# A change to a kernel

A Trainium2 kernel in raw Bass for eight cores. Each change is traced through the code before it is run; then its result is given, and at the end why.

## The inputs

From the reference program:

~~~python
D_MODEL = 1024
BATCH = 1
SEQ = 512
DEPTH = 1
MEM_LEN = 256
HEAD_DIM = 64
N_FOX_HEADS = (D_MODEL // 2) // HEAD_DIM
N_MOBA_HEADS = (D_MODEL // 2) // HEAD_DIM
FOX_WIDTH = N_FOX_HEADS * HEAD_DIM
MOBA_WIDTH = N_MOBA_HEADS * HEAD_DIM
MIX_WIDTH = FOX_WIDTH + MOBA_WIDTH
IN_COLS = 3 * FOX_WIDTH + N_FOX_HEADS + 3 * MOBA_WIDTH
FOX_Q_BLOCK = 128
MOBA_BLOCK = 256
MOBA_TOP_K = 3
MOBA_Q_BLOCK = 32
N_CROSS_HEADS = 4
CROSS_HEAD_DIM = D_MODEL // N_CROSS_HEADS
D_FF = 128 * (-(-(8 * D_MODEL // 3) // 128))
CONV_WIDTH = 3
EPS = 1e-6
kernel_name = "hymba_fox_moba_convffn_layer"
_drawn_inputs = setup_inputs
def setup_inputs(seed: int = 0) -> dict:
    key = jax.random.key(seed)
    ks = jax.random.split(key, 24)
    f32 = jnp.float32
    nrm = lambda k, shape, s: jax.random.normal(k, shape, f32) * s
    gain = lambda k, shape: 1.0 + 0.02 * jax.random.normal(k, shape, f32)
    L = DEPTH
    return {
        "x": jax.random.normal(ks[0], (BATCH, SEQ, D_MODEL), f32),
        "mem": jax.random.normal(ks[1], (BATCH, MEM_LEN, D_MODEL), f32),
        "g_mix": gain(ks[2], (L, D_MODEL)),
        "w_in": nrm(ks[3], (L, D_MODEL, IN_COLS), D_MODEL ** -0.5),
        "b_forget": 3.0 + 0.5 * jax.random.normal(ks[4], (L, N_FOX_HEADS), f32),
        "g_fox": gain(ks[5], (L, FOX_WIDTH)),
        "g_moba": gain(ks[6], (L, MOBA_WIDTH)),
        "w_out": nrm(ks[7], (L, MIX_WIDTH, D_MODEL), MIX_WIDTH ** -0.5),
        "g_cross": gain(ks[8], (L, D_MODEL)),
        "g_mem": gain(ks[9], (L, D_MODEL)),
        "w_q_mem": nrm(ks[10], (L, D_MODEL, D_MODEL), D_MODEL ** -0.5),
        "w_kv_mem": nrm(ks[11], (L, D_MODEL, 2 * D_MODEL), D_MODEL ** -0.5),
        "w_o_mem": nrm(ks[12], (L, D_MODEL, D_MODEL), D_MODEL ** -0.5),
        "g_ffn": gain(ks[13], (L, D_MODEL)),
        "w_up": nrm(ks[14], (L, D_MODEL, 2 * D_FF), D_MODEL ** -0.5),
        "conv_w": nrm(ks[15], (L, CONV_WIDTH, D_FF), CONV_WIDTH ** -0.5),
        "conv_b": nrm(ks[16], (L, D_FF), 0.02),
        "w_down": nrm(ks[17], (L, D_FF, D_MODEL), D_FF ** -0.5),
        "g_final": gain(ks[18], (D_MODEL,)),
    }
def setup_inputs(seed=0):
    import zlib
    import numpy as np
    out = dict(_drawn_inputs(seed))
    spreads = {}
    factors = {'g_fox': 5.136,
     'g_moba': 5.024,
     'g_cross': 8.0,
     'g_mem': 8.0,
     'g_ffn': 4.792,
     'conv_b': 7.341,
     'g_final': 2.907}
    for name, (base, spread) in spreads.items():
        noise = np.random.default_rng([zlib.crc32(name.encode()), seed]).standard_normal(out[name].shape)
        drawn = base * np.exp(spread * noise) if base else spread * noise
        out[name] = __import__('jax').numpy.asarray(drawn.astype(out[name].dtype))
    for name, factor in factors.items():
        out[name] = (out[name] * factor).astype(out[name].dtype)
    return out
~~~

## The kernel

This version passes the check below. Parts that the changes do not touch are left out, as marked.

~~~python
from contextlib import ExitStack, contextmanager
import numpy as np
import concourse.bass as bass
from concourse import mybir
F32 = mybir.dt.float32
F32R = mybir.dt.float32r
I32 = mybir.dt.int32
ALU = mybir.AluOpType
ACT = mybir.ActivationFunctionType
AX_X = mybir.AxisListType.X
P = 128
NCORES = 8
EPS = 1e-6
BIG = 1.0e30
FLT_MAX = 3.0e38
SEQ, D, MEM = 512, 1024, 256
HD = 64
NH = 8
GW = NH * HD
FF = 2816
TAPS = 3
NX, XD = 4, 256
OWN = SEQ // NCORES
CARRY = TAPS - 1
TOK = OWN + CARRY
KT, NT, MT, FT = D // P, SEQ // P, MEM // P, FF // P
NPAIR = GW // P
CH = 1024
NBLK = 6
LAST_F = FF - 512 * (NBLK - 1)
W_IN = 12
MEMK0 = 2 * W_IN
MEMV0 = MEMK0 + KT
WO0 = MEMV0 + 2
MEMV1 = WO0 + 8
WQ0 = MEMV1 + 2
MEMV2 = WQ0 + 8
XO0 = MEMV2 + 4
UP0 = XO0 + 8
DN0 = UP0 + 8 * (NBLK - 1) + 4
NW = DN0 + FT
KQ_ORDER = [[("K", 0), ("K", 1), ("K", 2)] + [("Q", j) for j in range(KT // 2)] + [("K", 3)],
            [("K", p) for p in range(NPAIR)] + [("Q", j) for j in range(KT // 2)]]
def kq_chunk(kind, g, i):
    return W_IN * g + KQ_ORDER[g].index((kind, i))
XO_ORDER = [(j, half) for j in range(NX - 2) for half in range(2)] + \
           [(j, half) for half in range(2) for j in (NX - 2, NX - 1)]
DN_J = FT // 2
DN_ORDER = [(j, half) for j in range(DN_J - 2) for half in range(2)] + \
           [(j, half) for half in range(2) for j in (DN_J - 2, DN_J - 1)]
DN_END = [(DN_J - 1, half) for half in range(2)]
def memv_chunk(c):
    return (MEMV0, MEMV1, MEMV2, MEMV2 + 2)[c]
CUT_CHUNKS = sorted({kq_chunk("K", g, p) for g in range(2) for p in range(NPAIR)} |
                    {W_IN * g + 8 + i for g in range(2) for i in range(4)} | set(range(MEMK0, MEMV0)) |
                    {memv_chunk(c) + i for c in range(4) for i in range(2)} |
                    {UP0 + 8 * b + kk for b in range(NBLK) for kk in range(4)})
DIRECT = set(range(NW)) - set(CUT_CHUNKS)
USE_ORDER = list(range(MEMV0)) + list(range(WO0, WO0 + 8)) + [MEMV0, MEMV0 + 1] + list(range(WQ0, WQ0 + 8)) + \
            [MEMV1, MEMV1 + 1] + list(range(MEMV2, MEMV2 + 2)) + list(range(XO0, XO0 + 4)) + \
            [MEMV2 + 2, MEMV2 + 3] + list(range(XO0 + 4, NW))
USED = [USE_ORDER.index(c) + 1 for c in range(NW)]
def ring_order():
    k3 = kq_chunk("K", 0, 3)
    order = [("xT", 0), ("w", 0)] + [("xT", i) for i in range(1, 4)] + \
            [("w", 1), ("xs", 0), ("xs", 1), ("w", 2), ("xs", 2), ("xs", 3), ("w", 3), ("w", 4), ("w", k3)]
    for c in [c for c in range(5, NW) if c != k3]:
        order += {W_IN + 2: [("ms", 0)], W_IN + 3: [("ms", 1)], W_IN + 4: [("mT", 0)], W_IN + 5: [("mT", 1)]}.get(c, [])
        order.append(("w", c))
    return order
RING = ring_order()
NRING = len(RING)
RPOS = {e: r for r, e in enumerate(RING)}
CUT = [e[0] in ("xT", "mT") or e[0] == "w" and e[1] not in DIRECT for e in RING]
HALVED = (("xT", 0), ("w", 0), ("xT", 1))
def pieces(e):
    return 2 if e[0] == "xT" or e == ("w", 0) else 1
SPLITS = [sum(cut * pieces(e) for e, cut in zip(RING[:r + 1], CUT)) for r in range(NRING)]
SPLITS[0] = SPLITS[1] = SPLITS[2]
ROUNDS = SPLITS
X_PIECE = [1, 3, 4, 5] + [SPLITS[RPOS[("xT", k // 2)]] - 1 + k % 2 for k in range(4, KT)]
W0_PIECE = [2, 6]
SQUARED = [sum(e[0] in ("xs", "ms") for e in RING[:r + 1]) for r in range(NRING)]
RAW = 8
HL = 4
OPENING = {("w", MEMV0 + 1): ("X", 2), ("w", WO0 + 1): ("T", 2), ("w", WO0 + 3): ("K", 4), ("w", WQ0 + 2): ("H", 8),
           ("w", MEMV2 + 2): ("V", 2), ("w", XO0 + 4): ("S", 1), ("w", UP0 + 4): ("G", 2), ("w", UP0 + 8): ("F", 2),
           ("w", UP0 + 16): ("M", 4)}
SLOT_KIND = ["R"] * RAW + [kind for kind, n in OPENING.values() for _ in range(n)]
SLOTS = len(SLOT_KIND)
FIRST_OF = {kind: e for e, (kind, _) in OPENING.items()}
def free_after(e):
    if e[0] != "w":
        return -1
    return USED[e[1]] + 0.5 if e[1] in DIRECT else USED[e[1]] - 3
def ring_slots():
    slots, uses, before = [], [], []
    free, last = {s: s - 2 * RAW for s in range(RAW)}, {}
    n = RAW
    for r, e in enumerate(RING):
        for s in range(n, n + OPENING.get(e, ("", 0))[1]):
            free[s], n = -1, s + 1
        s = min(free, key=lambda s: (free[s], s)) if r >= RPOS[("w", W_IN)] else r % RAW
        before.append(last.get(s))
        last[s] = r
        slots.append(s)
        uses.append(slots.count(s))
        free[s] = free_after(e)
        if SLOT_KIND[s] == "T":
            del free[s]
    return slots, uses, before
SLOT, USE, BEFORE = ring_slots()
def cut_slots():
    slots, last = {}, {}
    for i, c in enumerate(CUT_CHUNKS):
        slots[c] = i % HL
        last[c] = CUT_CHUNKS[i - HL] if i >= HL else None
    return slots, last
CUT_SLOT, CUT_BEFORE = cut_slots()
UNITS = []
for _g in range(2):
    UNITS += [("K", _g, p) for p in range(NPAIR)] + [("V", _g, 0, 0)]
    UNITS += [("V", _g, 0, i) for i in range(1, NT)] + [("V", _g, 1, i) for i in range(NT)]
UNITS += [("MK", m) for m in range(KT)]
UNITS += [("MV", c, i) for c in range(4) for i in range(MT)]
UPOS = {u: n for n, u in enumerate(UNITS)}
HI_UNITS = [sum(u[0] in ("K", "MK") for u in UNITS[:n + 1]) for n in range(len(UNITS))]
K_UNITS = [sum(u[0] in ("K", "MK") for u in UNITS[:n + 1]) for n in range(len(UNITS))]
def next_cut(c):
    return next((n for n in CUT_BEFORE if CUT_BEFORE[n] == c), None)
def last_chunk(u):
    if u[0] == "K":
        return kq_chunk(*u)
    if u[0] == "V" and u[3] == NT - 1:
        return W_IN * u[1] + 8 + 2 * u[2] + 1
    if u[0] == "MK":
        return MEMK0 + u[1]
    if u[0] == "MV" and u[2] == MT - 1:
        return memv_chunk(u[1]) + 1
    return None
PLAIN = [sum(last_chunk(u) is None for u in UNITS[:n + 1]) for n in range(len(UNITS))]
def first_steps():
    pe, ew, late = [], [], []
    seen = RPOS[("w", 2)]
    def cut_chunk(c):
        nonlocal seen
        for r in range(seen + 1, RPOS[("w", c)] + 1):
            if RING[r][0] != "w":
                ew.append(RING[r])
            elif RING[r][1] not in DIRECT:
                ew.append(("W", RING[r][1]))
        seen = max(seen, RPOS[("w", c)])
    def cut_after(c):
        n = next_cut(c)
        if n is not None and n < MEMV1:
            cut_chunk(n)
    def unit(u, chunks=()):
        pe.append(u)
        ew.append(u)
        for c in chunks:
            cut_after(c)
        if u[0] in ("K", "MK"):
            ew.append((u[0] + "L",) + u[1:])
        ew.extend(late)
        late.clear()
    def attend(*steps):
        for s in steps:
            pe.append(s)
            ew.append(s)
            if s[0] == "S":
                ew.append(("N", s[1]))
            if s[0] == "Y":
                late.append(("YS", s[1]))
    def group(g, tail):
        c0 = W_IN * g
        S, T, Y = (lambda t: ("S", 5 * g + t)), (lambda t: ("T", 5 * g + t)), (lambda p: ("Y", NPAIR * g + p))
        if g == 0:
            pe.extend([("K", 0, 1), ("K", 0, 2), ("RX",)] + [("Q", 0, j) for j in range(KT // 2)])
            ew.extend([("RX",), ("K", 0, 0), ("K", 0, 1), ("KL", 0, 0), ("KL", 0, 1)])
            cut_chunk(kq_chunk("K", 0, 3))
            ew.append(("K", 0, 2))
            cut_chunk(W_IN - 4)
            ew.append(("KL", 0, 2))
            cut_chunk(W_IN - 3)
            ew.extend([("C0",), ("QS", 0), ("C1",)])
            unit(("K", 0, 3))
        else:
            for p in range(NPAIR):
                if p >= 2:
                    cut_after(c0 + p)
                unit(("K", g, p))
                if p < len(tail):
                    attend(*tail[p])
                cut_after(c0 + p)
                if p == 2:
                    ew.append(("MN",))
            ew.append(("MS",))
            pe.extend([("Q", g, j) for j in range(KT // 2)])
            cut_after(c0 + 4)
            ew.append(("QS", g))
        ew.append(("QT", g))
        if g:
            cut_after(c0 + 5)
        unit(("V", g, 0, 0))
        if g == 0:
            ew.extend([("C2",), ("C3",)])
        steps = [[S(0)], [S(1)], [T(0), S(2)], [T(1)], [Y(0), S(3)], [T(2)], [T(3), S(4)], [Y(1), T(4)], [Y(2)], [Y(3)]]
        if g == 0:
            steps.insert(0, [])
        for n in range(2 * NT - 1):
            c, i = divmod(n + 1, NT)
            unit(("V", g, c, i), (c0 + 8 + 2 * c, c0 + 9 + 2 * c) if i == NT - 1 else ())
            if (g, n) == (1, 1):
                pe.append(("RM",))
                ew.append(("RM",))
            attend(*steps.pop(0))
            if (g, n) == (0, 0):
                cut_chunk(W_IN - 2)
                cut_chunk(W_IN - 1)
        return steps
    tail = group(1, group(0, []))
    tail = [[tail[0][0]], [tail[0][1]], tail[1], [], tail[2]]
    for m in range(KT):
        unit(("MK", m))
        if m < len(tail):
            attend(*tail[m])
        cut_after(MEMK0 + m)
        if m == KT - 1:
            pe.append(("YN",))
            ew.append(("YN",))
    return pe, ew
def hymba_layer(nc, stream, own, own_t, small, const, g_final, out):
    with ExitStack() as ctx:
        def sb(name, shape, dt=F32):
            return ctx.enter_context(nc.sbuf_tensor(name, shape, dt))
        def sem(name):
            return ctx.enter_context(nc.semaphore(name))
        bank = [ctx.enter_context(nc.psum_tensor(f"bank{b}", [P, 512], F32)) for b in range(8)]
        PJ, SC, PT, YB = bank[0:3], bank[3:5], bank[5:7], bank[7]
        @contextmanager
        def in_turn():
            with ExitStack() as turn_ctx:
                yield lambda name, shape, dt=F32: turn_ctx.enter_context(nc.sbuf_tensor(name, shape, dt))
        raw = sb("raw", [P, 6, CH])
        w_h, w_l = sb("w_h", [P, HL, CH], F32R), sb("w_l", [P, HL, CH], F32R)
        vec = sb("vec", [P, 193])
        cst = sb("cst", [P, 665 + OWN])
        ident = cst[:, 0:P]
        pos, pos_c, keep, ones = cst[:, 128:129], cst[:, 129:130], cst[:, 130:131], cst[:, 136:137]
        h = sb("h", [P, D])
        h_t = sb("h_t", [P, KT, TOK])
        xot = sb("xot", [P, KT, TOK])
        qx_h, qx_l = sb("qx_h", [P, KT, TOK], F32R), sb("qx_l", [P, KT, TOK], F32R)
        y_f = sb("y_f", [P, KT, TOK])
        sq = sb("sq", [P, KT, TOK])
        ones_row = y_f[0:NH, :, :].rearrange("p k t -> p (k t)")[:, 0:SEQ]
        y_sq, y_acc = sq[:, 0, :], sq[:, 1:3, :]
        ones_all = sb("ones_all", [P, P])
        r_q = sb("r_q", [P, TOK])
        nmax = sb("nmax", [P, 4])
        CLOW, CPACK = 32, 48
        ZLOW = 32
        def carried(t, d, hh):
            return t[d, :, 2 * hh:2 * hh + 2]
        def carried_low(t, d, hh):
            return t[d, :, CLOW + 2 * hh:CLOW + 2 * hh + 2]
        def carried_of(t, p):
            return t[:, :, :].rearrange("p a b -> p (a b)")[:, CPACK * p:CPACK * (p + 1)]
        k_s = sb("k_s", [P, 2, SEQ])
        r_spread = k_s[:, 0, :]
        lg = sb("lg", [P, 2, SEQ])
        with ExitStack() as early:
            wf = early.enter_context(nc.sbuf_tensor("wf", [P, KT, ZLOW + NH], F32R))
        pr = sb("pr", [P, 2, SEQ])
        prx = lg[:, :, :].rearrange("p a b -> p (a b)")
        fz = [lg[0:NH, 0, :], lg[0:NH, 1, :], pr[0:NH, 0, :], pr[0:NH, 1, :]]
        minima, sums, inv_s = sb("minima", [P, 16]), sb("sums", [P, 16]), sb("inv_s", [P, 16])
        S_X, S_MEM, S_H1, S_H2, S_FIN = range(5)
        ss, ms, mh, rm = (sb(n, [P, 5, 8]) for n in ("ss", "ms", "mh", "rm"))
        NEWTON = 3
        rs = sb("rs", [P, 5, NEWTON + 1, 8])
        halves = sb("halves", [P, 3])
        r_x, r_g, r_dup = sb("r_x", [P, 1]), sb("r_g", [P, 1]), sb("r_dup", [P, 1])
        with in_turn() as sbt:
            q_f = sbt("q_f", [P, NPAIR, TOK])
            q_h, q_l = sbt("q_h", [P, NPAIR, P], F32R), sbt("q_l", [P, NPAIR, P], F32R)
            qc = sbt("qc", [P, NPAIR, CPACK + 4], F32R)
            c_hl = sbt("c_hl", [P, SEQ], F32R)
            s_low = sbt("s_low", [16, SEQ])
            f_mask, dist = sbt("f_mask", [P, SEQ]), sbt("dist", [P, SEQ])
            fc_mask, mc_bias = sbt("fc_mask", [16, SEQ]), sbt("mc_bias", [16, SEQ])
            m_bias = sbt("m_bias", [P, 2, SEQ])
            pt = sbt("pt", [P, 2, NT, 2 * TOK])
            pc = sbt("pc", [P, NT, 16])
        more_h = sb("more_h", [P, 8, CH])
        with in_turn() as sbt:
            sel = sbt("sel", [P, 528 + CPACK - 16], F32R)
            r_row = sbt("r_row", [P, SEQ + MEM])
        with in_turn() as sbt:
            xp_f = sbt("xp_f", [P, 2 * NX, TOK])
        with in_turn() as sbt:
            gf = sbt("gf", [P, D])[0:OWN, :]
        sb("past_r_row", [P, 1328])
# ... lines 304 to 331 left out
        V_MIX, V_MEM, V_Y, V_CROSS, V_FFN, V_CW, V_CB, V_B, V_WF = 0, 8, 16, 24, 32, 40, 106, 128, 129
        def col(k):
            return vec[:, k:k + 1]
# ... lines 335 to 373 left out
        PE_STEPS, EW_STEPS = first_steps()
        FINAL = (slice(0, 512), slice(512, 768), slice(768, D))
        def flat(t):
            return t[:, :, :].rearrange("p a b -> p (a b)")
        def cut_slot(c):
            return w_h[:, CUT_SLOT[c], :], w_l[:, CUT_SLOT[c], :]
        def w_view(c, kind):
            n = {"F": P, "V": 256, "T": 512}[kind]
            return tuple(w.rearrange("p (k n) -> p k n", n=n) for w in cut_slot(c))
        def unit_done(eng, s):
            c = last_chunk(s)
            if c is None:
                eng.wait_ge(pj_done, PLAIN[UPOS[s]])
            else:
                eng.wait_ge(used, USED[c])
        def chunk_ready(eng, c):
            if c in DIRECT:
                entry_landed(eng, RPOS[("w", c)])
            else:
                eng.wait_ge(split, SPLITS[RPOS[("w", c)]])
        def entry(r):
            s = SLOT[r]
            views = [raw[:, n, :] for n in range(6)] + [more[:, n, :] for n in (6, 7)] + \
                    [more_x[:, n, :] for n in range(2)] + [more_t[:, n, :] for n in range(2)] + \
                    [more[:, n, :] for n in range(4)] + [more_h[:, n, :] for n in range(8)] + \
                    [more[:, n, :] for n in (4, 5)] + [flat(k_s)] + [more_f[:, n, :] for n in (0, 2, 1, 3)] + \
                    [more_m[:, n, :] for n in range(4)]
            return views[s]
        def entry_landed(eng, r):
            eng.wait_ge(landed[SLOT[r]], 16 * USE[r])
        def round_w(act, c):
            r = RPOS[("w", c)]
            entry_landed(act, r)
            if CUT_BEFORE[c] is not None:
                act.wait_ge(used, USED[CUT_BEFORE[c]])
            nc.scalar.activation(cut_slot(c)[0], entry(r), ACT.Copy).then_inc(rounded, 1)
        def cut_w(dve, c):
            r = RPOS[("w", c)]
            dve.wait_ge(rounded, ROUNDS[r])
            o_h, o_l = cut_slot(c)
            nc.vector.tensor_tensor(o_l, entry(r), o_h.bitcast(F32), ALU.subtract).then_inc(split, 1)
        def inv_rms(dve, s, sums_in, rows, n, width, base=None):
            done = 0
            cols = [slice(e, e + 1) for e in range(n)] if n <= 2 else [slice(0, n)]
            def done_step(per_column):
                nonlocal done
                done += per_column * len(cols)
                dve.wait_ge(rms[s], done)
            for e in cols:
                x = sums_in[:, e]
                if base is None:
                    nc.vector.tensor_scalar(ms[0:rows, s, e], x, 1.0 / width, EPS, ALU.mult, ALU.add)\
                      .then_inc(rms[s], 1)
                    nc.vector.tensor_scalar(mh[0:rows, s, e], x, -0.5 / width, -0.5 * EPS, ALU.mult, ALU.add)\
                      .then_inc(rms[s], 1)
                else:
                    nc.vector.scalar_tensor_tensor(out=ms[0:rows, s, e], in0=x, scalar=1.0 / width, in1=base[0],
                                                   op0=ALU.mult, op1=ALU.add).then_inc(rms[s], 1)
                    nc.vector.scalar_tensor_tensor(out=mh[0:rows, s, e], in0=x, scalar=-0.5 / width, in1=base[1],
                                                   op0=ALU.mult, op1=ALU.add).then_inc(rms[s], 1)
            done_step(2)
            for e in cols:
                nc.vector.tensor_scalar(rs[0:rows, s, 0, e].bitcast(I32), ms[0:rows, s, e].bitcast(I32), -0.5,
                                        float(0x5f3759df), ALU.mult, ALU.add).then_inc(rms[s], 1)
            done_step(1)
# ... lines 439 to 454 left out
        RMS_DONE = 3 + 2 * NEWTON
# ... lines 456 to 473 left out
        def over(r, n):
            return r.unsqueeze(1).to_broadcast([P, n, r.shape[-1]])
        def tiles(b, n, w):
            return b[:, 0:n * w].rearrange("p (f t) -> p f t", t=w)
        def half_of(t, half):
            return t[:, 4 * half:4 * half + 4, :]
        def gains(at, half):
            return vec[:, at + 4 * half:at + 4 * half + 4].unsqueeze(2).to_broadcast([P, 4, TOK])
        def rinv(s, e, rows=P):
            return rs[0:rows, s, NEWTON, e:e + 1]
        block = ctx.enter_context(nc.Block())
        @block.sync
        def _(sp):
            sp.dma_start(vec[:, :], small).then_inc(vec_landed, 16)
            for r in range(NRING):
                if BEFORE[r] is not None:
                    if RING[BEFORE[r]][0] in ("xs", "ms"):
                        sp.wait_ge(squared, SQUARED[BEFORE[r]])
                    elif CUT[BEFORE[r]]:
                        sp.wait_ge(split, SPLITS[BEFORE[r]])
                    else:
                        sp.wait_ge(used, USED[RING[BEFORE[r]][1]])
                if RING[r] == FIRST_OF["X"]:
                    sp.wait_ge(used, MEMK0)
# ... lines 498 to 507 left out
                if RING[r] == FIRST_OF["M"]:
                    sp.wait_ge(used, USED[MEMV2 + 3])
                if RING[r] == FIRST_OF["G"]:
                    sp.wait_ge(xs_done, 1)
# ... lines 512 to 518 left out
                else:
                    sp.dma_start(entry(r), stream[r]).then_inc(landed[SLOT[r]], 16)
                if RING[r] == ("xs", 2):
                    sp.dma_start(h[0:TOK, :], own).then_inc(own_landed, 16)
                if RING[r] == ("xs", 3):
                    sp.dma_start(h_t[:, :, :], own_t).then_inc(ownt_landed, 16)
                    sp.dma_start(cst[:, :], const).then_inc(const_landed, 16)
# ... lines 526 to 552 left out
            def slope_bias(p):
                if p >= 2:
                    pool.wait_ge(lg_done, 5 + p)
                nc.gpsimd.tensor_scalar(m_bias[:, p % 2, :], dist[:, :], cst[:, 131 + p:132 + p], None, ALU.mult)\
                  .then_inc(mb_ready, 1)
            slope_bias(0)
            slope_bias(1)
            def put_carried(g, p):
                n = NPAIR * g + p
                pool.wait_ge(pt_put, 5 * g + 1)
                if n >= 2:
                    pool.wait_ge(y_done, n - 1)
                for hh in range(2):
                    nc.gpsimd.tensor_copy(pt[:, n % 2, :, TOK * hh + OWN:TOK * (hh + 1)],
                                          pc[:, :, 4 * p + 2 * hh:4 * p + 2 * hh + 2]).then_inc(pc_put, 1)
            def square_y(n):
                g, p = divmod(n, NPAIR)
                pool.wait_ge(y_out, n + 1)
                if p >= 2:
                    pool.wait_ge(y_summed, (NPAIR - 1) * g + p - 1)
                nc.gpsimd.tensor_tensor(y_acc[:, g, :] if p == 0 else y_sq, y_f[:, n, :], y_f[:, n, :],
                                        ALU.mult).then_inc(y_squared, 1)
                if p == 0:
                    return
                pool.wait_ge(y_squared, n + 1)
                nc.gpsimd.tensor_tensor(y_acc[:, g, :], y_acc[:, g, :], y_sq, ALU.add).then_inc(y_summed, 1)
# ... lines 579 to 595 left out
        def _(act):
# ... lines 597 to 600 left out
            def round_xt(i):
                r = RPOS[("xT", i)]
                for j in range(2):
                    k = 2 * i + j
                    if j == 0 and RING[r] in HALVED:
                        act.wait_ge(half_landed[r], 16)
                    else:
                        entry_landed(act, r)
                    nc.scalar.activation(x_h[:, k, :], entry(r)[:, j * SEQ:(j + 1) * SEQ], ACT.Copy,
                                         scale=col(V_MIX + k)).then_inc(rounded, 1)
                    if k in (0, 3):
                        round_w0(k // 3)
            def round_w0(n):
                if n:
                    entry_landed(act, 1)
                else:
                    act.wait_ge(half_landed[1], 16)
                part_ = slice(512 * n, 512 * (n + 1))
                nc.scalar.activation(cut_slot(0)[0][:, part_], entry(1)[:, part_], ACT.Copy).then_inc(rounded, 1)
            def square_rows(name, i):
                r = RPOS[(name, i)]
                entry_landed(act, r)
                s = S_X if name == "xs" else S_MEM
                if (name, i) == ("xs", 0):
                    act.wait_ge(cleared, 1)
                nc.scalar.activation(entry(r), entry(r), ACT.Square, accum_out=ss[:, s, i:i + 1]).then_inc(squared, 1)
            def round_mt(i):
                r = RPOS[("mT", i)]
                entry_landed(act, r)
                for j in range(4):
                    k = 4 * i + j
                    ins = nc.scalar.activation(m_h[:, k, :], entry(r)[:, j * MEM:(j + 1) * MEM], ACT.Copy,
                                               scale=col(V_MEM + k))
                ins.then_inc(rounded, 1)
            def exp_row(t):
                rows = 16 if t % 5 == 0 else P
                if rows == 16:
                    act.wait_ge(s_done, t + 1)
                    if t:
                        act.wait_ge(lg_done, 1)
                    nc.scalar.activation(s_low[:, :], SC[t % 2][CLOW:CLOW + 16, :], ACT.Copy).then_inc(s_low_put, 1)
                act.wait_ge(lg_done, t + 1)
                if t >= 2:
                    act.wait_ge(pt_turned, t - 1)
                nc.scalar.activation(pr[0:rows, t % 2, :], lg[0:rows, t % 2, :], ACT.Exp, scale=-1.0,
                                     bias=minima[0:rows, t:t + 1], accum_out=sums[0:rows, t:t + 1]).then_inc(p_exp, 1)
            for i in range(4):
                round_xt(i)
            round_w(act, 1)
            square_rows("xs", 0)
            square_rows("xs", 1)
            round_w(act, 2)
            square_rows("xs", 2)
            act.wait_ge(own_landed, 16)
            nc.scalar.activation(junk[0:TOK, :], h[0:TOK, :], ACT.Square, accum_out=ss[0:TOK, S_X, NT:NT + 1])\
              .then_inc(own_squared, 1)
            square_rows("xs", 3)
            act.wait_ge(z_done, 1)
            nc.scalar.activation(fz[1], YB[ZLOW:ZLOW + NH, :], ACT.Copy).then_inc(z_low, 1)
# ... lines 660 to 662 left out
            for s in EW_STEPS:
                kind = s[0]
                if kind == "W":
                    round_w(act, s[1])
                elif kind == "mT":
                    round_mt(s[1])
                elif kind == "ms":
                    square_rows("ms", s[1])
                elif kind == "RX":
                    act.wait_ge(r_turned, 1)
# ... lines 673 to 732 left out
            def square_half(half, ready, n, signal):
                act.wait_ge(ready, n)
                nc.scalar.activation(half_of(sq, half), half_of(h_t, half), ACT.Square).then_inc(signal, 1)
            def mv_put(c, i):
                unit_done(act, ("MV", c, i))
                if (c, i) == (0, 0):
                    act.wait_ge(used, USED[WO0 + 3])
                nc.scalar.activation(vm_f[:, i, 256 * c:256 * (c + 1)], PJ[UPOS[("MV", c, i)] % 3][:, 0:256], ACT.Copy,
                                     scale=rinv(S_MEM, i)).then_inc(vm_put, 1)
            def round_qx(half):
                act.wait_ge(used, USED[WQ0 + 4 * half + 3])
                nc.scalar.activation(half_of(qx_h, half), tiles((SC[1], PT[0])[half], 4, TOK), ACT.Copy).then_inc(qx_hi, 1)
            def xexp(hp):
                act.wait_ge(nmax_ready, hp + 1)
                for j in (2 * hp, 2 * hp + 1):
                    nc.scalar.activation(prx[0:TOK, j * MEM:(j + 1) * MEM], SC[hp][0:TOK, (j % 2) * MEM:(j % 2 + 1) * MEM],
                                         ACT.Exp, scale=r_x[0:TOK, :], bias=nmax[0:TOK, j:j + 1],
                                         accum_out=sums[0:TOK, 10 + j:11 + j]).then_inc(xp_exp, 1)
            def put_xp(hp):
                act.wait_ge(xp_turned, hp + 1)
                nc.scalar.activation(half_of(xp_f, hp), tiles((PT[1], YB)[hp], 4, TOK), ACT.Copy).then_inc(xp_put, 1)
# ... lines 754 to 790 left out
            def g_scale(b):
                act.wait_ge(used, USED[UP0 + 8 * b + 3])
                act.wait_ge(rg_ready, 1)
                if b >= 2:
                    act.wait_ge(g_turned, b - 1)
                w = 512 if b < NBLK - 1 else LAST_F
                nc.scalar.activation(g_tok[0:TOK, b % 2, 0:w], (SC[1], PT[0])[b % 2][0:TOK, 0:w], ACT.Copy,
                                     scale=r_g[0:TOK, :]).then_inc(g_scaled, 1)
            def u_scale(b):
                act.wait_ge(used, USED[UP0 + 8 * b + 7])
                act.wait_ge(rdup_ready, 2)
                if b >= 2:
                    act.wait_ge(u_turned, b - 1)
                nc.scalar.activation(u_tok[:, b % 2, 0:256], (PT[1], YB)[b % 2][:, 0:256], ACT.Copy, scale=r_dup[:, :])\
                  .then_inc(u_scaled, 1)
            def nf(b):
                return 4 if b < NBLK - 1 else LAST_F // P
            def keep_gates(b):
                n = nf(b)
                act.wait_ge(g_turned, b + 1)
                if b >= 2:
                    act.wait_ge(g_conv, b - 1)
                src = tiles(PJ[(0, 2)[b % 2]], n, TOK)
                nc.scalar.activation(g_t[:, b % 2, 0:n, CARRY:TOK], src[:, :, 0:OWN], ACT.Copy).then_inc(g_kept, 1)
                nc.scalar.activation(g_t[:, b % 2, 0:n, 0:CARRY], src[:, :, OWN:TOK], ACT.Copy).then_inc(g_kept, 1)
            def newest_tap(b):
                act.wait_ge(g_kept, 2 * (b + 1))
                if b >= 2:
                    act.wait_ge(hid_ready, b - 1)
                for f in range(nf(b)):
                    ins = nc.scalar.activation(g_c[:, b % 2, f, :], g_t[:, b % 2, f, CARRY:TOK], ACT.Identity,
                                               scale=col(V_CW + 2 * FT + 4 * b + f), bias=col(V_CB + 4 * b + f))
                ins.then_inc(g_tap2, 1)
            def silu(b):
                act.wait_ge(g_conv, b + 1)
                n = nf(b)
                nc.scalar.activation(g_c[:, b % 2, 0:n, :], g_c[:, b % 2, 0:n, :], ACT.Silu).then_inc(g_silu, 1)
# ... lines 828 to 856 left out
        def _(dve):
# ... lines 858 to 861 left out
            def cut_xt(i):
                r = RPOS[("xT", i)]
                for j in range(2):
                    k = 2 * i + j
                    dve.wait_ge(rounded, X_PIECE[k])
                    nc.vector.scalar_tensor_tensor(
                        out=x_l[:, k, :], in0=entry(r)[:, j * SEQ:(j + 1) * SEQ], scalar=col(V_MIX + k),
                        in1=x_h[:, k, :].bitcast(F32), op0=ALU.mult, op1=ALU.subtract).then_inc(split, 1)
                    if k in (0, 3):
                        cut_w0(k // 3)
            def cut_w0(n):
                dve.wait_ge(rounded, W0_PIECE[n])
                part_ = slice(512 * n, 512 * (n + 1))
                o_h, o_l = cut_slot(0)
                nc.vector.tensor_tensor(o_l[:, part_], entry(1)[:, part_], o_h[:, part_].bitcast(F32), ALU.subtract)\
                  .then_inc(split, 1)
            def cut_mt(i):
                r = RPOS[("mT", i)]
                dve.wait_ge(rounded, ROUNDS[r])
                for j in range(4):
                    k = 4 * i + j
                    ins = nc.vector.scalar_tensor_tensor(
                        out=m_l[:, k, :], in0=entry(r)[:, j * MEM:(j + 1) * MEM], scalar=col(V_MEM + k),
                        in1=m_h[:, k, :].bitcast(F32), op0=ALU.mult, op1=ALU.subtract)
                ins.then_inc(split, 1)
            def spread(s, n):
                nc.vector.tensor_copy(r_spread[:, 0:n * P].rearrange("p (i j) -> p i j", i=n),
                                      rs[:, s, NEWTON, 0:n].unsqueeze(2).to_broadcast([P, n, P]))\
                  .then_inc(r_spread_ready, 1)
            def k_cut(s, o_h, o_l, w):
                u = UPOS[s]
                dve.wait_ge(pj_hi, HI_UNITS[u])
                nc.vector.tensor_tensor(o_l, k_s[:, (K_UNITS[u] - 1) % 2, 0:w], o_h.bitcast(F32), ALU.subtract)\
                  .then_inc(pj_free, 1)
            def k_scale(s, w, at):
                u = UPOS[s]
                n = K_UNITS[u] - 1
                unit_done(dve, s)
                dve.wait_ge(r_row_ready, 2 if at else 1)
                if n >= 2:
                    prev = [v for v in UNITS if v[0] in ("K", "MK")][n - 2]
                    dve.wait_ge(pj_free, UPOS[prev] + 1)
                nc.vector.tensor_tensor(k_s[:, n % 2, 0:w], PJ[u % 3][:, 0:w], r_row[:, at:at + w], ALU.mult)\
                  .then_inc(k_scaled, 1)
            def v_cut(s, o_h, o_l, scale):
                u = UPOS[s]
                dve.wait_ge(pj_hi, HI_UNITS[u])
                nc.vector.scalar_tensor_tensor(out=o_l, in0=PJ[u % 3][:, 0:256], scalar=scale, in1=o_h.bitcast(F32),
                                               op0=ALU.mult, op1=ALU.subtract).then_inc(pj_free, 1)
            def logits(t):
# ... lines 912 to 927 left out
                nc.vector.tensor_tensor_reduce(lg[0:rows, t % 2, :], SC[t % 2][0:rows, :], add, 1.0, FLT_MAX,
                                               ALU.add, ALU.min, minima[0:rows, t:t + 1]).then_inc(lg_done, 1)
            nc.vector.memset(ss[:, S_X, :], 1.0).then_inc(cleared, 1)
            nc.vector.memset(ones_row, 1.0)
# ... lines 932 to 944 left out
            for s in EW_STEPS:
# ... lines 946 to 951 left out
                elif kind == "MS":
                    dve.wait_ge(pj_free, UPOS[("K", 1, NPAIR - 1)] + 1)
                    spread(S_MEM, MT)
                elif kind == "mT":
                    cut_mt(s[1])
                elif kind == "C0":
# ... lines 958 to 963 left out
                    dve.wait_ge(f_dve, 2)
                    nc.vector.tensor_scalar(fz[2], fz[3], vec[0:NH, V_B:V_B + 1], 0.0, ALU.add, ALU.min)\
                      .then_inc(f_dve, 1)
                elif kind == "C2":
# ... lines 968 to 984 left out
                elif kind == "QS":
                    g = s[1]
                    dve.wait_ge(used, USED[kq_chunk("Q", g, KT // 2 - 1)])
                    dve.wait_ge(rq_ready, 1)
                    if g == 1:
# ... lines 990 to 1027 left out
            def h1_part(g, half):
                n = 2 * g + half
                dve.wait_ge(used, USED[WO0 + 2 * n + 1])
                t, o = half_of(h_t, half), tiles(tmp[:, half, :], 4, TOK)
                if g == 1:
                    dve.wait_ge(h1_add, half + 1)
                nc.vector.tensor_tensor(o, tiles((SC, PT)[g][half], 4, TOK), over(r_y[:, g * TOK:(g + 1) * TOK], 4), ALU.mult)\
                  .then_inc(h1_scaled, 1)
                dve.wait_ge(h1_scaled, n + 1)
                nc.vector.tensor_tensor(t, t, o, ALU.add).then_inc(h1_add, 1)
            def with_gain(half, ready, n, gain, signal):
                dve.wait_ge(ready, n)
                nc.vector.tensor_tensor(half_of(a_f, half), half_of(h_t, half), gains(gain, half), ALU.mult)\
                  .then_inc(signal, 1)
            def low_qx(half):
                dve.wait_ge(qx_hi, half + 1)
                nc.vector.tensor_tensor(half_of(qx_l, half), tiles((SC[1], PT[0])[half], 4, TOK),
                                        half_of(qx_h, half).bitcast(F32), ALU.subtract).then_inc(qx_lo, 1)
            def xmax(hp):
                dve.wait_ge(xs_done, hp + 1)
                m = minima[0:TOK, 10 + 2 * hp:12 + 2 * hp]
                nc.vector.tensor_reduce(m, SC[hp][0:TOK, :].rearrange("p (a b) -> p a b", a=2), AX_X, ALU.max)\
                  .then_inc(xmax_ready, 1)
                dve.wait_ge(xmax_ready, hp + 1)
                dve.wait_ge(rx_ready, 1)
                nc.vector.tensor_scalar(nmax[0:TOK, 2 * hp:2 * hp + 2], m, r_x[0:TOK, :], -1.0, ALU.mult, ALU.mult)\
                  .then_inc(nmax_ready, 1)
            def norm_xp(hp):
                dve.wait_ge(xp_exp, 2 * hp + 2)
                nc.vector.reciprocal(inv_s[0:TOK, 10 + 2 * hp:12 + 2 * hp], sums[0:TOK, 10 + 2 * hp:12 + 2 * hp])\
                  .then_inc(xinv, 1)
                dve.wait_ge(xinv, hp + 1)
                for j in (2 * hp, 2 * hp + 1):
                    p = prx[0:TOK, j * MEM:(j + 1) * MEM]
                    ins = nc.vector.tensor_scalar(p, p, inv_s[0:TOK, 10 + j:11 + j], None, ALU.mult)
                ins.then_inc(xp_norm, 1)
            def put_ox(hp):
                dve.wait_ge(xv_done, hp + 1)
                nc.vector.tensor_copy(half_of(ox_f, hp), tiles((PT[0], SC[0])[hp], 4, TOK)).then_inc(ox_put, 1)
# ... lines 1067 to 1093 left out
            def h2_part(half):
                dve.wait_ge(used, USED[XO0 + (5, 7)[half]])
                t = half_of(h_t, half)
                nc.vector.tensor_tensor(t, tiles((PT[1], YB)[half], 4, TOK), t, ALU.add).then_inc(h2_add, 1)
# ... lines 1098 to 1106 left out
            def nf(b):
                return 4 if b < NBLK - 1 else LAST_F // P
            def last_u():
                b = NBLK - 1
                dve.wait_ge(u_turned, b - 1)
                dve.wait_ge(g_scaled, b + 1)
                nc.vector.tensor_scalar(u_tok[0:OWN, b % 2, 0:LAST_F], (SC[1], PT[0])[b % 2][0:OWN, LAST_F:2 * LAST_F],
                                        rinv(S_H2, 0, OWN), None, ALU.mult).then_inc(u_scaled, 1)
            def older_taps(b):
                dve.wait_ge(g_tap2, b + 1)
                for tap, signal in ((1, g_tap1), (0, g_conv)):
                    for f in range(nf(b)):
                        o = g_c[:, b % 2, f, :]
                        ins = nc.vector.scalar_tensor_tensor(out=o, in0=g_t[:, b % 2, f, tap:tap + OWN],
                                                             scalar=col(V_CW + tap * FT + 4 * b + f), in1=o,
                                                             op0=ALU.mult, op1=ALU.add)
                    ins.then_inc(signal, 1)
                    if tap:
                        dve.wait_ge(signal, b + 1)
# ... lines 1126 to 1150 left out
            def h_half(half):
                return h[0:OWN, half * 512:(half + 1) * 512]
            def add_packed(half):
                t = h_half(half)
                dve.wait_ge(used, NW - 3 + 2 * half)
                nc.vector.tensor_copy(t[:, 0:256], (SC[1], PT[1])[half][0:OWN, 0:256]).then_inc(o_mid, 1)
            def add_end(n):
                f = FINAL[n]
                dve.wait_ge(o_mid, 1 if n == 0 else 2)
                dve.wait_ge(o_part, 1 if n == 0 else 2)
                t, o = h[0:OWN, f], (YB, PT[0], PJ[1])[n][0:OWN, f.start % 512:(f.stop - 1) % 512 + 1]
                nc.vector.tensor_tensor(t, o, t, ALU.add).then_inc(o_add, 1)
            def gain(n):
                f = slice(256 * n, 256 * (n + 1))
                nc.vector.tensor_tensor(final[:, f], h[0:OWN, f], gf[:, f], ALU.mult).then_inc(gained, 1)
            def column(t, e):
                return t[0:OWN, S_FIN, e:e + 1]
# ... lines 1168 to 1179 left out
            for n in range(2):
                dve.wait_ge(sq3, n + 1)
                for t, w in ((ms, 1.0), (mh, -0.5)):
                    if n == 0:
                        nc.vector.tensor_scalar(column(t, 1), halves[0:OWN, 0:1], w / D, w * EPS, ALU.mult, ALU.add)\
# ... lines 1185 to 1190 left out
            dve.wait_ge(sq3, 3)
            inv_rms(dve, S_FIN, halves[0:OWN, 2:3], OWN, 1, D, (column(ms, 2), column(mh, 2)))
            nc.vector.scalar_tensor_tensor(out=h[0:OWN, 512:D], in0=h[0:OWN, 512:D], scalar=rinv(S_FIN, 0, OWN),
                                           in1=gf[:, 512:D], op0=ALU.mult, op1=ALU.mult).then_inc(final_dve, 1)
        @block.tensor
        def _(pe):
            def mm3(o, sh, sl, mh, ml, start, stop):
                nc.tensor.matmul(o, sl, mh, start=start, stop=False)
                nc.tensor.matmul(o, sh, ml, start=False, stop=False)
                return nc.tensor.matmul(o, sh, mh, start=False, stop=stop)
            def k_tile(c, o, a_h, a_l):
                chunk_ready(pe, c)
                wh, wl = w_view(c, "F")
                for k in range(KT):
                    last = mm3(o, wh[:, k, :], wl[:, k, :], a_h[:, k, :], a_l[:, k, :], k == 0, k == KT - 1)
                last.then_inc(used, 1)
                return last
            def v_tile(c, o, a_h, a_l, t, signal_used):
                for k in range(KT):
                    if k % 4 == 0:
                        chunk_ready(pe, c + k // 4)
                    wh, wl = w_view(c + k // 4, "V")
                    last = mm3(o, a_h[:, k, t], a_l[:, k, t], wh[:, k % 4, :], wl[:, k % 4, :], k == 0, k == KT - 1)
                    if signal_used and k == 3:
                        last.then_inc(used, 1)
                if signal_used:
                    last.then_inc(used, 1)
                return last
            def two_tiles(o, w, a, start, stop):
                for n in range(2):
                    f = slice(n * HD, (n + 1) * HD)
                    ins = nc.tensor.matmul(o[f, :], w[:, f], a, start=start, stop=stop)
                return ins
            def one_tile(o, w, a, start, stop):
                return nc.tensor.matmul(o, w, a, start=start, stop=stop)
            def feature_rows(c, o, a, k0, first, last_k, product):
                chunk_ready(pe, c)
                wt = entry(RPOS[("w", c)]).rearrange("p (k n) -> p k n", n=512)
                for j in range(2):
                    k = k0 + j
                    for f in range(4):
                        ins = product(o[:, f * TOK:(f + 1) * TOK], wt[:, j, f * P:(f + 1) * P], a[:, k, :],
                                        k == first and f == 0, k == last_k and f == 3)
                ins.then_inc(used, 1)
            def turn(o, src, rows):
                return nc.tensor.transpose(o, src, ident[0:rows, 0:rows])
            def turn_r(n, signal):
                pe.wait_ge(r_spread_ready, signal)
                for i in range(n):
                    last = turn(PT[0][:, i * P:(i + 1) * P], r_spread[:, i * P:(i + 1) * P], P)
                if n == NT:
                    last = turn(PT[1][:, 0:TOK], k_s[0:TOK, 1, 0:P], TOK)
                last.then_inc(r_turned, 1)
            def bank_free(u):
                if u >= 3:
                    if UNITS[u - 3][0] in ("K", "MK"):
                        pe.wait_ge(k_scaled, K_UNITS[u - 3])
                    elif UNITS[u - 3][0] == "MV":
                        pe.wait_ge(vm_put, u - 3 - UPOS[("MV", 0, 0)] + 1)
                    else:
                        pe.wait_ge(pj_free, u - 2)
# ... lines 1252 to 1287 left out
            def values(n):
                g, p = divmod(n, NPAIR)
                pe.wait_ge(pt_put, 5 * g + p + 2)
                pe.wait_ge(pc_put, 2 * (n + 1))
                pe.wait_ge(pj_free, UPOS[("V", g, p // 2, NT - 1)] + 1)
                pe.wait_ge(y_out, n)
                for k in range(NT):
                    for hh in range(2):
                        last = nc.tensor.matmul(YB[hh * HD:(hh + 1) * HD, 0:TOK], v_f[:, k, p * P + hh * HD:p * P + (hh + 1) * HD],
                                                pt[:, n % 2, k, hh * TOK:(hh + 1) * TOK], start=k == 0, stop=k == NT - 1)
                last.then_inc(y_done, 1)
            def unit(s):
# ... lines 1300 to 1304 left out
                elif s[0] == "MK":
                    pe.wait_ge(split, SPLITS[RPOS[("mT", 1)]])
                    last = k_tile(MEMK0 + s[1], o[:, 0:MEM], m_h, m_l)
                elif s[0] == "V":
                    _, g, c, i = s
                    last = v_tile(W_IN * g + 8 + 2 * c, o[:, 0:256], x_h, x_l, slice(i * P, (i + 1) * P), i == NT - 1)
                elif s[0] == "MV":
                    _, c, i = s
# ... lines 1313 to 1370 left out
            def wq(half, kk):
                pe.wait_ge(a1_full, kk // 2 + 1)
                feature_rows(WQ0 + 4 * half + kk, (SC[1], PT[0])[half], a_f, 2 * kk, 0, KT - 1,
                             one_tile if half else two_tiles)
            def xscores(hp):
                pe.wait_ge(qx_lo, hp + 1)
                for j in (2 * hp, 2 * hp + 1):
                    o = SC[hp][0:TOK, (j % 2) * MEM:(j % 2 + 1) * MEM]
                    for k in (2 * j, 2 * j + 1):
                        last = mm3(o, qx_h[:, k, :], qx_l[:, k, :], km_h[:, k, :], km_l[:, k, :], k == 2 * j, k == 2 * j + 1)
                last.then_inc(xs_done, 1)
            def turn_xp(hp):
                pe.wait_ge(xp_norm, hp + 1)
                for e in range(4):
                    last = turn((PT[1], YB)[hp][:, e * TOK:(e + 1) * TOK],
                                prx[0:TOK, hp * 512 + e * P:hp * 512 + (e + 1) * P], TOK)
                last.then_inc(xp_turned, 1)
            def xvalues(hp):
                pe.wait_ge(xp_put, hp + 1)
                pe.wait_ge(vm_put, 4 * (hp + 1))
                for e in range(4):
                    j = 2 * hp + e // 2
                    f = slice(j * XD + (e % 2) * P, j * XD + (e % 2 + 1) * P)
                    for t in range(MT):
                        last = two_tiles((PT[0], SC[0])[hp][:, e * TOK:(e + 1) * TOK], vm_f[:, t, f],
                                         xp_f[:, 2 * j + t, :], t == 0, t == MT - 1)
                last.then_inc(xv_done, 1)
            def wom(i):
                j, half = XO_ORDER[i]
                pe.wait_ge(ox_put, j // 2 + 1)
                feature_rows(XO0 + i, (PT[1], YB)[half], ox_f, 2 * j, 0, KT - 1, one_tile if i < 4 else two_tiles)
# ... lines 1402 to 1428 left out
            def own_rows(o, c, own, k0, last_k, first=None):
                chunk_ready(pe, c)
                w = entry(RPOS[("w", c)]).rearrange("p (k n) -> p k n", n=512)
                for j in range(2):
                    k = k0 + j
                    for a in range(2):
                        ins = nc.tensor.matmul(o[a * OWN:(a + 1) * OWN, 0:256], own(k), w[:, j, a * 256:(a + 1) * 256],
                                               start=k == first, stop=k == last_k)
                ins.then_inc(used, 1)
# ... lines 1438 to 1451 left out
            def ups(b):
                c0 = UP0 + 8 * b + 4
                if b >= 2:
                    pe.wait_ge(u_scaled, b - 1)
                for kk in range(4):
                    own_rows((PT[1], YB)[b % 2], c0 + kk, lambda k: a_f[:, k, 0:OWN], 2 * kk, KT - 1, 0)
            def nf(b):
                return 4 if b < NBLK - 1 else LAST_F // P
            def turn_g(b):
                pe.wait_ge(g_scaled, b + 1)
                if b >= 2:
                    pe.wait_ge(g_kept, 2 * (b - 1))
                for f in range(nf(b)):
                    last = turn(PJ[(0, 2)[b % 2]][:, f * TOK:(f + 1) * TOK], g_tok[0:TOK, b % 2, f * P:(f + 1) * P], TOK)
                last.then_inc(g_turned, 1)
            def turn_u(b):
                pe.wait_ge(u_scaled, b + 1)
                if b >= 2:
                    pe.wait_ge(hid_ready, b - 1)
                o = (PJ[1], SC[0])[b % 2]
                for f in range(2):
                    if b < NBLK - 1:
                        last = turn(o[:, f * P:(f + 1) * P], u_tok[:, b % 2, f * P:(f + 1) * P], P)
                    else:
                        last = turn(o[:, f * OWN:(f + 1) * OWN], u_tok[0:OWN, b % 2, f * P:(f + 1) * P], OWN)
                last.then_inc(u_turned, 1)
# ... lines 1478 to 1489 left out
            def residual(half):
                pe.wait_ge((g_scaled, u_scaled)[half], NBLK - 1)
                for kk in (0, 2, 1, 3):
                    a = kk // 2
                    nc.tensor.matmul((SC[1], PT[1])[half][a * OWN:(a + 1) * OWN, (kk % 2) * P:(kk % 2 + 1) * P],
                                     h_t[:, 4 * half + kk, 0:OWN], ident, start=kk % 2 == 0, stop=False)
            residual(0)
            residual(1)
            def down(c):
# ... lines 1499 to 1501 left out
                if (j, half) not in DN_END:
                    own_rows((SC[1], PT[1])[half], DN0 + c, lambda k: hid_f[:, k, :], k0, FT - 3)
                    return
                chunk_ready(pe, DN0 + c)
                w = entry(RPOS[("w", DN0 + c)]).rearrange("p (k n) -> p k n", n=512)
                for n, f in enumerate((slice(0, 256), slice(256, 512)) if half else (slice(0, 512),)):
                    o = (YB, PT[0], PJ[1])[half + n]
# ... lines 1509 to 1521 left out
def _tiles(w, rows, cols):
    a, b = rows
    return w[a * P:b * P, cols[0]:cols[1]].reshape(b - a, P, cols[1] - cols[0]).transpose(1, 0, 2).reshape(P, CH)
# ... lines 1525 to 1532 left out
    def mem_values(c):
        return [_tiles(w_kv, (4 * j, 4 * j + 4), (D + 256 * c, D + 256 * (c + 1))) for j in range(2)]
# ... lines 1535 to 1549 left out
def _constants(core):
# ... lines 1551 to 1568 left out
    c[:, 665:665 + OWN] = np.tile(np.eye(OWN, dtype=np.float32), (2, 1))
    return c
def kernel(x, mem, g_mix, w_in, b_forget, g_fox, g_moba, w_out, g_cross, g_mem, w_q_mem, w_kv_mem, w_o_mem,
# ... lines 1572 to 1574 left out
    x0, m0 = np.asarray(x)[0], np.asarray(mem)[0]
    first = lambda a: np.asarray(a)[0]
    chunks = _weights(first(w_in), first(w_kv_mem), first(w_out), first(w_q_mem), first(w_o_mem), first(w_up),
                      first(w_down))
    xt, mt = x0.T, m0.T
    entry = {"w": lambda i: chunks[i], "xs": lambda i: x0[i * P:(i + 1) * P], "ms": lambda i: m0[i * P:(i + 1) * P],
             "xT": lambda i: _tiles(xt, (2 * i, 2 * i + 2), (0, SEQ)),
             "mT": lambda i: _tiles(mt, (4 * i, 4 * i + 4), (0, MEM))}
    stream = np.ascontiguousarray(np.stack([entry[kind](i) for kind, i in RING]))
    columns = [np.asarray(a).reshape(-1, P) for a in (g_mix, g_mem, g_fox, g_moba, g_cross, g_ffn, conv_w, conv_b)]
# ... lines 1585 to 1593 left out
        before = x0[t0 - CARRY:t0] if core else x0[0:CARRY]
# ... lines 1595 to 1599 left out
    args = [nc.dram_tensor(n, a.shape, F32, kind="ExternalInput").ap() for n, a in in_maps[0].items()]
    out = nc.dram_tensor("out", (OWN, D), F32, kind="ExternalOutput").ap()
# ... lines 1602 to 1605 left out
~~~

## The check

Each version is built for the chip and then run in the instruction-level simulator with its race detector on. The run must end, and the outputs must be finite and agree with the reference within bounds. A version can fail by a data race, a semaphore race, a deadlock, NaN or inf, wrong values, a read of memory that it has not written, or a refusal by the build. The simulator fills memory that was never written with NaN and refuses most reads of bytes that still belong to an earlier tile.

## Change 1, to the kernel above

~~~diff
--- before.py
+++ after.py
@@ -90,8 +90,10 @@
 SLOTS = len(SLOT_KIND)
 FIRST_OF = {kind: e for e, (kind, _) in OPENING.items()}
 def free_after(e):
+    if e[0] in ("xT", "xs"):
+        return -1
     if e[0] != "w":
-        return -1
+        return W_IN if e[0] == "ms" else USED[W_IN + 8] - 2.5
     return USED[e[1]] + 0.5 if e[1] in DIRECT else USED[e[1]] - 3
 def ring_slots():
     slots, uses, before = [], [], []
~~~

### Trace

1. The diff has one hunk, in `free_after`. Entries `xT` and `xs` still return -1. Entry `ms` now returns `W_IN` = 12 instead of -1. Entry `mT` now returns `USED[W_IN + 8] - 2.5` instead of -1. Only `ring_slots` calls it, so `SLOT`, `USE` and `BEFORE` change; through them the addresses from `entry(r)`, the `landed` counts and the waits of the sync queue change. No shape, bank or new semaphore is involved.

2. Constants. `USE_ORDER` begins with `list(range(MEMV0))`, so `USED[c]` = c + 1 for c < 32. The `mT` value is 21 - 2.5 = 18.5. `USED` is defined above the function, so the names resolve.

3. Ring positions: xT0 0, w0 1, xT1–3 2–4, w1 5, xs0 6, xs1 7, w2 8, xs2 9, xs3 10, w3 11, w4 12, w7 13, w5 14, w6 15, w8–w11 16–19, w12 20, w13 21, ms0 22, w14 23, ms1 24, w15 25, mT0 26, w16 27, mT1 28, w17 29, w18–w23 30–35. Up to r = 19 the slot is r % 8, unchanged. Free values then: slot 0 (w8) 6, 1 (w9) 7, 2 (w10) 8, 3 (w11) 9, 4 (w4, direct) 5.5, 5 (w7) 5, 6 (w5) 6.5, 7 (w6) 7.5.

4. New assignment from r = 20 by smallest free value:
w12 slot 5 →10; w13 slot 4 →11; ms0 slot 0 →12; w14 slot 6 →12; ms1 slot 1 →12; w15 slot 7 →13; mT0 slot 2 →18.5; w16 slot 3 →17.5 (direct, 17 + 0.5); mT1 slot 5 →18.5; w17 slot 4 →18.5; w18 slot 0 →19.5; w19 slot 1 →20.5; w20 slot 6 →18; w21 slot 7 →19.
At w22 (r = 34) the values are 19.5, 20.5, 18.5, 17.5, 18.5, 18.5, 18, 19. The smallest is slot 3, whose last entry is w16. No opening helps, since the first is at w33.

5. The old assignment, for comparison: ms0 and w14 both took slot 0, ms1 and w15 slot 6, mT0 and w16 slot 1, mT1 and w17 slot 7, then w18–w21 slots 2, 3, 5, 4, and w22 slot 0 behind w14. That wait was on `split`, met early.

6. Are overwrites still ordered? w18 lands over ms0 behind `sp.wait_ge(squared, SQUARED[BEFORE[r]])`; w19 over ms1 likewise. Slots keep one `landed` semaphore each, and `USE` counts follow. No race arises here.

7. Can w22's new wait be met? w16 is a Q chunk and not in `CUT_CHUNKS`, so the sync engine takes `sp.wait_ge(used, USED[RING[BEFORE[r]][1]])`: `used` >= 17. The seventeenth increment comes from Q(1,0) on the tensor engine.

8. When is w22 needed? `CUT_CHUNKS` starts 0, 1, 2, 7, 8–15, 20–23, so `next_cut(14)` is 22. In group 1, `if p >= 2: cut_after(c0 + p)` runs before `unit(("K", g, p))`; at p = 2 it appends ("W", 22) to `ew` ahead of ("K",1,2). ScalarE runs `round_w(act, 22)` there, which begins with `entry_landed(act, r)`; VectorE's `cut_w` waits for `rounded`. Neither can go past w22 until it lands.

9. Can the tensor engine reach Q(1,0) meanwhile? Group 0 has eleven step lists and pops seven, so its tail is [T3,S4], [Y1,T4], [Y2], [Y3]. Tensor order in group 1: K10, T3, S4, K11, Y1, T4, K12, Y2, K13, Y3, then the Q steps. Chunks 14 and 15 were cut at the end of group 0, and K13's bank needs only K10 scaled, so K12 and K13 proceed. Y2 needs `y_out` >= 2, from Y1, before W22 in `ew`.

10. Y3 runs `values(3)`: `pe.wait_ge(y_out, n)` with n = 3. The third output is that of ("Y", 2), which `attend(*tail[2])` appends to `ew` after ("W", 22) and ("K",1,2). Its handler is left out, but GpSimd cannot evacuate the `YB` bank, having no PSUM access, as the Trainium skill states for PSUM; `square_y` itself waits on `y_out`. So the put belongs to ScalarE or VectorE at that step.

11. The cycle closes: w22's DMA waits for Q(1,0); Q(1,0) stands behind Y3; Y3 waits for the output of Y2; that output stands behind W22, which waits for w22's DMA.

12. Ranking: the cycle lies in static program order, so it holds on every schedule. No earlier race or bad value shows in the printed lines. The forecast is a hang in group 1's K section.

Verdict before the run: it deadlocks (chance of passing: 3 in 100).

### Result

The version deadlocked.

~~~text
DeadlockException: Deadlock detected!
simulate(): machine quiescent with 38 timeline(s) still parked — deadlock:
  Core 0: ACT waits for SP, SP waits for PE, PE waits for DVE, DVE waits for ACT.
  Core 0: ACT is stuck at I-568 (EventSemaphore, just before kernel.py:411): landed3 (Sem103) is 64 and must be >= 80. SP I-120 (DMACopy, kernel.py:522) would add 16, but SP is stuck at it; 4 more instructions would add to it.
  Core 0: SP is stuck at I-1
~~~

## Trying a fix

Steps 7 to 11 found it. `landed3` at 64, wanted at 80, is slot 3's fifth use, w22 behind w16 of step 4. The repair tried here keeps w22, and w23 with it, off `Q` slots; an `mT` value of 21 - 4 = 17, below 17.5, does that.

~~~diff
--- before.py
+++ after.py
@@ -94,5 +94,5 @@
         return -1
     if e[0] != "w":
-        return W_IN if e[0] == "ms" else USED[W_IN + 8] - 2.5
+        return W_IN if e[0] == "ms" else USED[W_IN + 8] - 4
     return USED[e[1]] + 0.5 if e[1] in DIRECT else USED[e[1]] - 3
 def ring_slots():
~~~

w22 takes slot 2 behind mT0 and w23 slot 5 behind mT1; both cuts precede ("W", 20). Picks through w21 stay, since all use values of at most 13. Before w24 the eight values match the original's, 17.5 to 21 for w16 to w23, so later predecessors match too. Only the raw slots are permuted. The remaining risk is a left-out guard tied to the address of one of them, slots 6 and 7 above all. Chance of passing: 90 in 100.

The patched version passed the check.

That w22 and w23 now wait on mT0's and mT1's splits follows from `ring_slots`; the pass agrees with it but shows no slot. It does show that no left-out guard made the check fail. The patch cures the fault and keeps the `ms` half of the change. It gives up the `mT` value of 18.5, so the mT slots rank ahead of w16's. A test of the predecessor in `ring_slots` is another place to mend, not tried. The patched version was not run on a chip.

## Why change 1 failed

A wait of the in-order sync queue may rest only on work that can finish while the load behind it has not landed, even with every engine that needs that load blocked on it. That rule follows from the code: `free_after` picks the slot, `BEFORE` picks the wait, and the values hold no trace of the order of `EW_STEPS`.

Before the change, w22 sat in slot 0 behind w14, and w23 in slot 6 behind w15, whose `split` counts come earlier. The cycle is of real semaphore waits, so a chip would hang too.

The trace in hindsight. The forecast was right. Steps 4, 7 and 8 decide it, and recounting confirms them.

Steps 9 and 10 rest on the left-out Y and YS handlers: if YS raises `y_out`, the tensor engine already stops at Y2, because the YS of pair 1 also follows W22. The cycle closes either way. The message settles that the tensor engine waits for VectorE, which step 10 left between two engines, but not at which step. The pass of the patched version, which changes only the `mT` value, confirms that this value set off the hang.

To carry over. When a change alters which buffer slot a queued load reuses, recompute the predecessor of each load, and check that the consumer of that predecessor can finish while every in-order engine that needs the new load stands blocked on it.
